# A change to a kernel

A Trainium2 kernel in raw Bass. Each change is traced through the code before it is run; then its result is given, and at the end why.

## The inputs

From the reference program:

~~~python
D_MODEL = 1024
BATCH = 1
SEQ = 256
DEPTH = 1
GLA_HEADS = 4
GLA_DK = 128
GLA_DV = 256
GLA_RANK = 16
GLA_TAU = 16.0
GLA_CHUNK = 64
MOBA_HEADS = 8
MOBA_DH = 64
MOBA_BLOCK = 256
MOBA_TOPK = 3
MOBA_Q_CHUNK = 16
REL_BUCKETS = 32
REL_MAX_DIST = 128
D_FF = 2816
CONV_W = 3
EPS = 1e-6
N_BRANCHES = 2
NEG_INF = -1e30
GLA_QK_W = GLA_HEADS * GLA_DK
GLA_V_W = GLA_HEADS * GLA_DV
MOBA_W = MOBA_HEADS * MOBA_DH
IN_SPLITS = (GLA_QK_W, GLA_QK_W, GLA_V_W, GLA_V_W, GLA_RANK, MOBA_W, MOBA_W, MOBA_W, N_BRANCHES * D_MODEL)
D_IN = 2 * GLA_QK_W + 2 * GLA_V_W + GLA_RANK + 3 * MOBA_W + N_BRANCHES * D_MODEL
D_MIX = D_MODEL
SB_HEADS = 8
SB_HEAD_DIM = 64
SB_WIDTH = SB_HEADS * SB_HEAD_DIM
POOL_WINDOWS = (2, 4, 8, 16)
POOL_GROUPS = len(POOL_WINDOWS)
POOL_WIDTH = D_MIX - SB_WIDTH
POOL_GROUP_DIM = POOL_WIDTH // POOL_GROUPS
IN_PROJ_COLS = 3 * SB_WIDTH + POOL_WIDTH
Q_BLOCK = 128
N_MEM = 256
MEM_HEADS = 4
MEM_HEAD_DIM = D_MODEL // MEM_HEADS
N_EXPERTS = 32
TOP_K = 4
def setup_inputs(seed=0):
    out = dict(first_inputs(seed))
    for name, value in second_inputs(seed + 1).items():
        if name != "x":
            out[name + "_2"] = value
    for name, value in third_inputs(seed + 2).items():
        if name != "x":
            out[name + "_3"] = value
    return out
def setup_inputs(seed=0):
    import zlib
    import numpy as np
    out = dict(_drawn_inputs(seed))
    spreads = {}
    factors = {'g_mem_q_2': 3.033,
     'b_expert_in_2': 5.637,
     'b_expert_out_2': 5.234,
     'l0_ffn1_norm_3': 3.948,
     'l0_a_q_norm_3': 8.0,
     'l0_a_k_norm_3': 8.0,
     'l0_idx_k_norm_3': 4.017,
     'l0_b_q_norm_3': 6.838,
     'l0_b_k_norm_3': 7.09,
     'l0_b_lq1_3': 3.402,
     'l0_b_lk1_3': 4.471,
     'l0_b_subln_3': 5.632,
     'l0_mem_norm_3': 8.0,
     'l0_mem_src_norm_3': 8.0,
     'l0_mem_q_norm_3': 8.0,
     'l0_mem_k_norm_3': 8.0,
     'l0_ffn2_norm_3': 7.668,
     'l1_ffn1_norm_3': 8.0,
     'l1_mix_norm_3': 8.0,
     'l1_c_q_norm_3': 8.0,
     'l1_c_k_norm_3': 8.0,
     'l1_c_rel_bias_3': 2.872,
     'l1_mem_norm_3': 8.0,
     'l1_mem_src_norm_3': 8.0,
     'l1_mem_q_norm_3': 8.0,
     'l1_mem_k_norm_3': 8.0,
     'l1_ffn2_norm_3': 28.255}
    for name, (base, spread) in spreads.items():
        noise = np.random.default_rng([zlib.crc32(name.encode()), seed]).standard_normal(out[name].shape)
        drawn = base * np.exp(spread * noise) if base else spread * noise
        out[name] = jnp.asarray(drawn.astype(out[name].dtype))
    for name, factor in factors.items():
        out[name] = (out[name] * factor).astype(out[name].dtype)
    return out
~~~

## The kernel

This version passes the check below. Parts that the changes do not touch are left out, as marked.

~~~python
import math
from contextlib import ExitStack
import numpy as np
import concourse.bass as bass
from concourse import mybir
F32 = mybir.dt.float32
ALU = mybir.AluOpType
ACT = mybir.ActivationFunctionType
AX_X = mybir.AxisListType.X
P = 128
T = 256
D = 1024
KT = D // P
CH = 4096
SLOTS = 5
NEG = -1e30
FF = 2816
FT = FF // P
E = 32
LOT = 64
# ... lines 21 to 26 left out
    at, out = 0, {}
# ... lines 28 to 62 left out
def constants():
# ... lines 64 to 75 left out
    first = np.arange(16)
# ... lines 77 to 91 left out
def up_pairs(a, b):
    n = a.shape[1] // 256
    a, b = (w.reshape(KT, P, n, 256).transpose(2, 1, 0, 3) for w in (a, b))
    return np.concatenate([a, b], 3).reshape(n, P, CH)
def columns(w):
    n = w.shape[1] // 512
    return w.reshape(KT, P, n, 512).transpose(2, 1, 0, 3).reshape(n, P, CH)
def rows(w):
# ... lines 100 to 105 stand in the diff
    w = f("w_in")[0]
# ... lines 107 to 113 stand in the diff
        w1 = f("w_expert_in_2")[0, e]
# ... lines 115 to 121 stand in the diff
            misc = np.concatenate([ik, ik, iw, np.zeros((D, 512 - 136), w.dtype)], 1)
            out += [columns(x) for x in (aq, bq, ak, bk, av, bv, misc, iq)]
# ... lines 124 to 130 stand in the diff
def small_of(a):
    s = np.zeros((P, N_SMALL), np.float32)
    f = lambda n: np.asarray(a[n])
# ... lines 134 to 161 left out
class Banks:
    def __init__(self, filled, emptied):
        self.filled, self.emptied = filled, emptied
        self.fills, self.of = [0] * 8, {}
    def begin(self, pe, key, bank):
        n = self.fills[bank]
        if n:
            pe.wait_ge(self.emptied[bank], n)
        self.fills[bank] += 1
        self.of[key] = (bank, n)
        return bank
    def skip(self, bank, times):
        self.fills[bank] += times
    def wait_filled(self, eng, key):
        bank, n = self.of[key]
        eng.wait_ge(self.filled[bank], n + 1)
        return bank
    def wait_emptied(self, eng, key):
        bank, n = self.of[key]
        eng.wait_ge(self.emptied[bank], n + 1)
def build(nc, stream, small_d, const_d, onehot_d, x_d, mem2_d, mem3_d, b_down_d, tables_d, out_d):
    n_chunks = stream.shape[0]
    with ExitStack() as ctx:
        def sb(name, cols, parts=P):
            return ctx.enter_context(nc.sbuf_tensor(f"sb_{name}", [parts, cols], F32))
        W = [sb(f"weights{s}", CH) for s in range(SLOTS)]
        X, H, SQ = sb("x", KT * T), sb("h", KT * T), sb("squares", KT * T)
        Q, K, O, R = sb("q", KT * T), sb("k", KT * T), sb("o", KT * T), sb("r", KT * T)
        V = sb("v", 3072)
        A = sb("a", 8192)
# ... lines 192 to 196 left out
        PS = [ctx.enter_context(nc.psum_tensor(f"ps{b}", [P, 512], F32)) for b in range(8)]
        sems = {}
        def sem(name):
            if name not in sems:
                sems[name] = ctx.enter_context(nc.semaphore(name))
            return sems[name]
        banks = Banks([sem(f"bank{b}_filled") for b in range(8)], [sem(f"bank{b}_emptied") for b in range(8)])
        loaded = [sem(f"slot{s}_loaded") for s in range(SLOTS + 1)]
# ... lines 205 to 211 left out
        def tile(buf, i, n=1):
            return buf[:, i * T:(i + n) * T]
        def tiles(buf, n, first=0):
            return [tile(buf, first + i) for i in range(n)]
# ... lines 216 to 223 left out
        MOE_FIRST = 35 + 14
        MOE_CHUNKS = 6
        def full(name, src, gain, dst, eps=eps6):
# ... lines 227 to 261 left out
        late(dict(full("l0_n1", X, lambda i: BOTH_GAINS[:, 8 + i:9 + i], H, eps_both),
                  first=dict(name="n_final2", gain=gain_of("g_final"), eps=eps5, then=1e-6)))
# ... lines 264 to 281 left out
        def half(buf, first, h, lo=0, n=T):
# ... lines 283 to 316 left out
        GLA = dict(EP=A[:, 4096:5120], EN=A[:, 5120:6144], KE=A[:, 6144:7168], KTOK=A[:, 7168:8192],
                   LOGA=SQ[:, 0:1024], T1=SQ[:, 1024:2048], ALR=O[0:33, 0:T], AT=TR[:, :])
        STATE = [None, R[:, 0:1024], R[:, 1024:2048], A[:, 5120:6144]]
# ... lines 320 to 325 stand in the diff
        def stick(h, kind):
            at = (4 * (h % 2) + kind) * 512
            return A[:, at:at + STICK]
# ... lines 329 to 335 left out
        PAIR = 2 * LOT
# ... lines 337 to 342 left out
        PAIR_CHUNKS = [(s, c) for c in range(MOE_CHUNKS) for s in range(2)]
# ... lines 344 to 346 left out
        MULTIPLIED = [(0, 0), (1, 0), (3, 1), (1, 1)]
        TURNED = [(2, 1), (0, 1), (3, 2), (0, 2)]
        RESULT = [(2, 2), (1, 2)]
        GATES_TURNED = (0, 3)
        class Lots:
# ... lines 352 to 354 left out
            def sem(self, name):
                return sem(f"{self.tag}_{name}")
            def fill(self, i, bank, k):
                return i * PAIR_FILLS[bank] + (self.base[bank] + k)
            def wait_filled(self, eng, i, fill):
                eng.wait_ge(self.filled[fill[0]], self.fill(i, *fill) + 1)
            def wait_emptied(self, eng, i, fill):
                eng.wait_ge(self.emptied[fill[0]], self.fill(i, *fill) + 1)
# ... lines 363 to 370 left out
        SCORE, LEFT, LAM = A[:, 6144:6656], A[:, 6656:7168], A[:, 7168:7296]
# ... lines 372 to 378 stand in the diff
            chunk = [0]
            pending = [0]
            ring = [0]
            norm_count, squares_count = [0], [0]
            half_used = [None]
            last_load, sevens = [None], [0]
            def mm(out, lhsT, rhs, start, stop, skip=False):
                ins = pe.matmul(out, lhsT, rhs, start=start, stop=stop, skip_group_check=skip)
                if pending[0]:
                    pending[0] = 0
                    ins.then_inc(released, 1)
                    return None
                return ins
            def next_chunk():
                c = chunk[0]
                chunk[0] += 1
                moe_end = MOE_FIRST + MOE_CHUNKS * E
                if c < MOE_FIRST:
                    slot, nth = c % SLOTS, c // SLOTS
                else:
                    slot = (c - moe_end) % SLOTS
                    nth = (c - moe_end) // SLOTS + loads_before_tail[slot]
                pe.wait_ge(loaded[slot], 16 * (nth + 1))
                last_load[0] = (slot, nth)
                return W[slot]
            def end_chunk():
                pending[0] = 1
# ... lines 406 to 490 left out
            def down(name, src, before={}, between={}, ready=lambda k: None):
                n = len(src)
                for i in range(4):
                    banks.begin(pe, (name, i), 4 + i)
                for c in range(-(-n // 4)):
                    w = next_chunk()
                    if c in before:
                        before[c]()
                    ks = range(4 * c, min(4 * c + 4, n))
                    if 4 * c + 4 < n:
                        order = [(k, m) for k in ks for m in range(KT)]
                    else:
                        order = [(k, 2 * i + m) for i in range(4) for k in ks for m in range(2)]
                    for k, m in order:
                        if m == 0:
                            ready(k)
                        ins = mm(PS[4 + m // 2][:, (m % 2) * T:(m % 2 + 1) * T],
                                 w[:, (k % 4) * D + m * P:(k % 4) * D + (m + 1) * P], src[k],
                                 k == 0 and m % 2 == 0, k == n - 1, True)
                        if k == n - 1 and m % 2:
                            ins.then_inc(banks.filled[4 + m // 2], 1)
                        if k in between and m == KT - 1:
                            between[k]()
                    end_chunk()
# ... lines 515 to 633 left out
            def values(name, a, h, probs, ready):
# ... lines 635 to 638 left out
                for m in range(-(-dh // P)):
                    for s in range(2):
                        w = min(dh, P)
                        skip = P if "causal" in a and s == 1 else 0
# ... lines 643 to 655 stand in the diff
                                                 for i, part in enumerate(("common", "second", "fifth", "fourth"))]
                def raw(k_half, n_half):
                    return lambda k, m: w[:, (4 * k_half + k) * 512 + n_half * T + m * P:(4 * k_half + k) * 512 + n_half * T + m * P + P]
                def combined(t):
                    return lambda k, m: t[:, k * T + m * P:k * T + m * P + P]
                def tokens(t_half, k_half):
                    return lambda k: H[:, (4 * k_half + k) * T + t_half * P:(4 * k_half + k) * T + t_half * P + P]
                def summed(s):
                    return lambda k: s[:, k * P:(k + 1) * P]
                def product(b, weights, moving, begins=False, ends=False):
                    for m in range(2):
                        for k in range(4):
                            ins = mm(PS[b][:, m * P:(m + 1) * P], weights(k, m), moving(k), begins and m == k == 0,
                                     ends and k == 3, True)
                    return ins
# ... lines 671 to 677 stand in the diff
                product(common, combined(t2), summed(s2)).then_inc(sem("products"), 1)
                product(fourth, combined(t4), tokens(1, 1), begins=True, ends=True).then_inc(banks.filled[fourth], 1)
                pe.wait_ge(sem("kept"), 3 * g + 2)
                product(fifth, raw(1, 1), summed(s4), ends=True).then_inc(banks.filled[fifth], 1)
# ... lines 682 to 687 stand in the diff
                fm(name, tiles(H, 8), 1, pairs=True, norm=f"{l}_n{nth}", between={0: lambda: late_sums(f"{l}_n{nth}")})
                for c in range(1, BY_SEVEN):
# ... lines 690 to 696 stand in the diff
                dh, per_unit = a["dh"], 1 if l == "b2" else 2
                n_tiles = 4 * dh // P
                O_tiles, weights = tiles(O, n_tiles), [None]
                def query(u):
                    fm_unit(f"{name}_q", tiles(H, 8), u, qn if u == 0 else None)
# ... lines 702 to 728 left out
                def onward(ks):
# ... lines 730 to 736 left out
                    w, last = weights[0], ks[-1] == n_tiles - 1
# ... lines 738 to 886 left out
            down("branch_a", tiles(O, 8))
            banks.wait_emptied(pe, ("moba", "out", 3))
            down("branch_b", tiles(Q, 4))
            down("w_out", tiles(GATES, 8), ready=lambda k: pe.wait_ge(sem("mixed"), k // 2 + 1))
            begin_norm("n_ffn")
# ... lines 892 to 898 stand in the diff
            tm("v2", h, 1)
            fm("u2", h, 1)
# ... lines 901 to 934 left out
            down("w_out2", tiles(O[:, 4 * T:], 4) + tiles(O, 4),
                 before={0: lambda: norm_done(pe, "n_pool"), 1: lambda: norm_done(pe, "n_sb")},
# ... lines 937 to 990 left out
                def begin(fill):
                    pe.wait_ge(L.emptied[fill[0]], L.fill(i, *fill))
                    return PS[fill[0]]
                def weights():
                    n = used[0]
                    used[0] += 1
                    slot = moe_order[n % MOE_CHUNKS]
                    pe.wait_ge(L.loaded[slot], (i * 2 + (n // MOE_CHUNKS + L.loaded_base[slot] + 1)) * 16)
                    return moe_slots[slot]
# ... lines 1000 to 1081 left out
                pe.wait_ge(sem("more_steps"), 1)
                pe.matmul(PS[0][0:E, 0:2], C("strict")[0:E, 0:E], MORE[:, 8:10], start=True, stop=True
                          ).then_inc(sem("more_sums"), 1)
                pe.wait_ge(sem("more_steps"), 2)
# ... lines 1086 to 1182 left out
        def _(act):
            steps = [0]
            def link(ins):
                steps[0] += 1
                ins.then_inc(sem("act_steps"), 1)
                act.wait_ge(sem("act_steps"), steps[0])
# ... lines 1189 to 1191 left out
            def copy(key, dst, src=lambda b: PS[b][:, :], func=ACT.Copy, scale=1.0):
                b = banks.wait_filled(act, key)
                act.activation(dst, src(b), func, scale=scale).then_inc(banks.emptied[b], 1)
# ... lines 1195 to 1230 left out
            def late_root(name):
# ... lines 1232 to 1234 left out
                act.activation(n.get("factors", RSTD)[:, cols], PS[b][:, cols], ACT.Sqrt, bias=n["eps"],
                               scale=n["inv"]).then_inc(banks.emptied[b], 1)
            def first_root(name):
                n = NORMS[name]
                b = banks.wait_filled(act, (n["first"]["name"], 0))
                act.activation(RSTD_X[:, :], PS[b][:, 0:T], ACT.Sqrt, bias=n["first"]["eps"],
                               scale=n["inv"]).then_inc(banks.emptied[b], 1)
            def token_factors(name):
                act.wait_ge(sem("factors"), LATE[name] + 1)
            def exps(slot, b, causal, factor=None):
                for t in range(2):
                    cols = keys(causal, t)
                    ins = act.activation(ex(slot)[:, cols], PS[b][:, cols], ACT.Exp, bias=stat("nmax", slot)[:, t:t + 1],
                                         scale=factor[:, t:t + 1] if factor is not None else 1.0,
# ... lines 1249 to 1270 left out
            def softmax_pairs(name, fill=lambda p: None):
                n = ATT[name]["heads"] // 2
                for p in range(n + 3):
# ... lines 1274 to 1287 left out
                    if p >= 3:
                        copy((name, "out", p - 3), PAIRED[name](p - 3), lambda b: PS[b][:, 0:T])
            def copy_out(name, a, h):
                dh = a["dh"]
# ... lines 1292 to 1298 stand in the diff
                late_root(f"{l}_n{nth}")
# ... lines 1300 to 1305 left out
                def gate(c):
                    act.wait_ge(sem(f"{name}_scaled"), c)
                    if c >= 2:
                        act.wait_ge(sem(f"{name}_act"), 2 * (c - 1))
                    act.activation(TR[:, (c % 2) * 512:(c % 2 + 1) * 512], EX[:, 0:512], ACT.Silu
                                   ).then_inc(sem(f"{name}_silu"), 1)
                for c in range(1, BY_SEVEN):
# ... lines 1313 to 1329 left out
                        banks.wait_emptied(act, (name, "fifth", c - 1))
# ... lines 1331 to 1336 stand in the diff
                               ACT.Silu).then_inc(sem("conv_silu"), 1)
            def memory(l, qn, before):
                name = "mem2" if l == "b2" else f"{l}_mem"
                squares_only(qn, before)
                late_root(qn)
                if l != "b2":
                    squares_only(f"{l}_nmq", x_ready(f"{name}_q"))
                    b = banks.wait_filled(act, (f"{l}_nmq", 0))
                    act.activation(RQ, PS[b][:, 0:8], ACT.Sqrt, bias=NORMS[f"{l}_nmq"]["eps"],
                                   scale=1.0).then_inc(banks.emptied[b], 1)
# ... lines 1347 to 1354 left out
            squares_only("n_mix", lambda eng, part: eng.wait_ge(sem("x_loaded"), 16))
            act.wait_ge(sem("const_loaded"), 16)
            late_root("n_mix")
            for t in range(2):
                b = banks.wait_filled(act, ("z", t))
                t1 = GLA["T1"][:, t * 512:(t + 1) * 512]
# ... lines 1361 to 1381 left out
            def in_place(name, buf, u, func):
                banks.wait_emptied(act, (name, u))
                act.activation(tile(buf, 2 * u, 2), tile(buf, 2 * u, 2), func).then_inc(sem(f"{name}_act"), 1)
# ... lines 1385 to 1394 left out
            for j in range(FT):
                if j in (3, 9):
                    name = {3: "n_memkv2", 9: "n_mem3"}[j]
                    squares_only(name, lambda eng, part: eng.wait_ge(sem(f"{name}_loaded"), 16))
# ... lines 1399 to 1401 left out
                if j >= 2:
                    act.wait_ge(sem("conv_act"), j - 1)
                for m in range(2):
                    c = m * FT + j
                    act.activation(EX[:, (j % 2) * 512 + m * T:(j % 2) * 512 + (m + 1) * T],
                                   SCALED[:, (j % 2) * 512 + m * T:(j % 2) * 512 + (m + 1) * T],
                                   ACT.Identity, bias=S("conv_b", c, c + 1), scale=S("conv_w2", c, c + 1)
                                   ).then_inc(sem("conv_own"), 1)
# ... lines 1410 to 1415 stand in the diff
            token_factors("n_mix2")
# ... lines 1417 to 1419 left out
            for i in range(8 + 1):
                if i < 8:
                    b = banks.wait_filled(act, ("sb_z", i))
                    t1 = stick(i, 0)
# ... lines 1424 to 1427 left out
                    act.activation(t1, t1, ACT.Ln, bias=1.0).then_inc(sem("sb_softplus"), 1)
# ... lines 1429 to 1488 left out
            for l in ("l0", "l1"):
# ... lines 1490 to 1498 left out
                if l == "l0":
# ... lines 1500 to 1529 left out
                    squares("l0_nsub", lambda eng, part: [banks.wait_emptied(eng, ("diff", "out", 2 * part + q)) for q in range(2)])
# ... lines 1531 to 1537 left out
                before = x_ready(f"{l}_ffn2_down")
        @block.vector
        def _(dve):
            steps = [0]
            def link(ins):
# ... lines 1543 to 1549 stand in the diff
                dve.wait_ge(sem("dve_more_steps"), more_steps[0])
            def norm_out(name):
# ... lines 1552 to 1558 left out
                        ins = dve.scalar_tensor_tensor(out=n["dst"][:, i * T:(i + 1) * T], in0=n["src"][:, i * T:(i + 1) * T],
                                                       scalar=n["gain"](i), in1=tile(SQ, i // n["group"]),
                                                       op0=ALU.mult, op1=ALU.mult)
                        if i % 2 or i == n["n"] - 1:
                            ins.then_inc(sem("norm_results"), 1)
            def add_part(name, i, scale=1.0):
                b = banks.wait_filled(dve, (name, i))
                dve.scalar_tensor_tensor(out=tile(X, 2 * i, 2), in0=PS[b][:, :], scalar=scale, in1=tile(X, 2 * i, 2),
                                         op0=ALU.mult, op1=ALU.add).then_inc(banks.emptied[b], 1)
            def add_x(name, scale=1.0):
                for i in range(4):
                    add_part(name, i, scale)
            def late_norm(name, x_part, meanwhile=lambda: None):
                n = NORMS[name]
                def add_squares(part):
                    dve.wait_ge(sem("norm_squares"), squares_number[name] + part + 1)
                    if part:
                        if "first" in n:
                            dve.tensor_tensor(tile(R, 0, 2), tile(R, 0, 2), tile(R, 2 * part, 2), ALU.add)
                        link(dve.tensor_tensor(tile(SQ, 0, 2), tile(SQ, 0, 2), tile(SQ, 2 * part, 2), ALU.add))
                for part in range(4):
                    x_part(part)
                    for i in (2 * part, 2 * part + 1):
                        ins = dve.tensor_scalar(tile(n["dst"], i), tile(n["src"], i), n["gain"](i), None, ALU.mult)
                    ins.then_inc(sem("norm_results"), 1)
                    if part:
                        add_squares(part - 1)
                add_squares(3)
                if "first" in n:
                    dve.tensor_tensor(tile(R, 0), tile(R, 0), tile(R, 1), ALU.add)
                    link(dve.tensor_tensor(tile(SQ, 0), tile(SQ, 0), tile(SQ, 1), ALU.add))
                    dve.scalar_tensor_tensor(out=tile(SQ, 0), in0=tile(R, 0), scalar=n["first"]["then"], in1=tile(SQ, 0),
                                             op0=ALU.mult, op1=ALU.add).then_inc(sem("squares_summed"), 1)
                else:
                    dve.tensor_tensor(tile(SQ, 0), tile(SQ, 0), tile(SQ, 1), ALU.add).then_inc(sem("squares_summed"), 1)
                meanwhile()
                banks.wait_emptied(dve, (name, 0))
                cols = slice(T if name == "n_moe" else 0, T + 2)
                dve.reciprocal(RSTD[:, cols], RSTD[:, cols]).then_inc(sem("factors"), 1)
                dve.wait_ge(sem("factors"), LATE[name] + 1)
# ... lines 1599 to 1611 left out
                    ins = dve.scalar_tensor_tensor(out=tile(n["dst"], i), in0=tile(n["src"], i), scalar=n["gain"](i),
                                                   in1=RSTD_X[:, :], op0=ALU.mult, op1=ALU.mult)
# ... lines 1614 to 1622 left out
            def x_added_part(name, scale=1.0):
                def part(i):
                    add_part(name, i, scale)
                    banks.wait_emptied(dve, (name, i))
                return part
# ... lines 1628 to 1684 left out
            def sum_tokens():
                part = lambda t, k: H[:, :].rearrange("p (k t) -> p k t", t=T)[:, 4 * k:4 * k + 4, t * P:(t + 1) * P]
                s1, s2, s3, s4 = [s.rearrange("p (k t) -> p k t", t=P) for s in TOKEN_SUMS]
                done = sem("tokens_summed")
                for dst, a, b, op in ((s1, part(1, 0), part(1, 1), ALU.add), (s2, s1, part(0, 0), ALU.subtract),
                                      (s3, part(0, 0), part(1, 0), ALU.subtract), (s4, part(0, 1), s2, ALU.subtract)):
                    token_steps[0] += 1
                    dve.tensor_tensor(dst, a, b, op).then_inc(done, 1)
                    dve.wait_ge(done, token_steps[0])
            def combine(name, c):
                slot, nth = seven_at[name, c]
# ... lines 1696 to 1708 stand in the diff
                    norm_done(dve, f"{l}_n{nth}")
                    sum_tokens()
                    combine(name, 1)
                late_norm(f"{l}_n{nth}", x_part, prepare)
                for j in range(2):
                    scale_pair((name, j), EX[:, j * 512:j * 512 + 512])
                for j in range(2):
                    dve.wait_ge(sem(f"{name}_silu"), j + 1)
                    dve.tensor_tensor(tile(A, j), TR[:, j * T:(j + 1) * T], EX[:, j * 512 + T:j * 512 + 2 * T],
                                      ALU.mult).then_inc(sem(f"{name}_act"), 1)
                by_tile = lambda ap: ap.rearrange("p (m t) -> p m t", m=2)
                gates, ups = EX[:, 0:512], EX[:, 512:1024]
                def add(key, kept, dst, t):
                    b, _ = banks.of[key]
                    return dve.tensor_tensor(by_tile(dst)[:, :, t * P:(t + 1) * P], by_tile(PS[b][:, 0:T]), by_tile(kept), ALU.add)
                for c in range(1, BY_SEVEN):
# ... lines 1725 to 1730 stand in the diff
                    b = banks.wait_filled(dve, (name, "second", c))
                    dve.wait_ge(sem("kept"), 3 * g + 1)
                    add((name, "second", c), KEPT[0], gates, 0).then_inc(banks.emptied[b], 1)
                    b = banks.wait_filled(dve, (name, "fifth", c))
                    dve.wait_ge(sem("kept"), 3 * g + 3)
                    add((name, "fifth", c), KEPT[2], ups, 0).then_inc(banks.emptied[b], 1)
# ... lines 1737 to 1739 left out
                    add((name, "common", c), KEPT[1], ups, 1).then_inc(banks.emptied[b], 1)
                    banks.wait_emptied(dve, (name, "common", c))
                    factor = FACTOR.unsqueeze(1).broadcast_to([P, 2, T])
                    dve.tensor_tensor(by_tile(gates), by_tile(gates), factor, ALU.mult).then_inc(sem(f"{name}_scaled"), 1)
                    link(dve.tensor_tensor(by_tile(ups), by_tile(ups), factor, ALU.mult))
# ... lines 1745 to 1750 stand in the diff
                if l == "b2":
# ... lines 1752 to 1766 left out
            late_norm("n_mix", lambda part: dve.wait_ge(sem("x_loaded"), 16))
# ... lines 1768 to 1772 left out
            dve.memset(GLA["ALR"][32:33, :], 1.0).then_inc(banks.emptied[b], 1)
# ... lines 1774 to 1795 left out
            at = GLA["AT"].rearrange("p (n i) -> p n i", i=P)
# ... lines 1797 to 1839 left out
            def convolve(j):
# ... lines 1841 to 1843 left out
                for k, s in ((1, 1), (0, 2)):
                    for m in range(2):
                        c = m * FT + j
                        last = dve.scalar_tensor_tensor(out=e[:, m * T + s:(m + 1) * T], in0=u[:, m * T:(m + 1) * T - s],
# ... lines 1848 to 1851 left out
                last.then_inc(sem("conv_summed"), 1)
                dve.wait_ge(sem("conv_silu"), j + 1)
                dve.tensor_tensor(tile(A, j), TR[:, (j % 2) * T:(j % 2 + 1) * T], e[:, T:2 * T], ALU.mult
                                  ).then_inc(sem("conv_act"), 1)
            late_norm("n_ffn", x_added_part("w_out"))
            for j in range(FT + 1):
                if j < FT:
                    if j >= 2:
                        dve.wait_ge(sem("conv_act"), j - 1)
# ... lines 1861 to 1865 left out
                if 9 <= j <= 12:
# ... lines 1867 to 1875 stand in the diff
            scale_units("u2", R, range(2))
            for u in range(2):
                banks.wait_emptied(dve, ("u2", u))
            src = R[:, 0:4 * T]
            g4 = lambda ap: ap.rearrange("p (g t) -> p g t", t=T)
            bufs = [POOLED, POOL_B]
            for i in range(4):
                sh = 1 << i
                dst = bufs[i % 2]
                s4, d4 = g4(src), g4(dst)
# ... lines 1886 to 1895 left out
            dve.tensor_tensor(POOLED, POOLED, R[:, 0:4 * T], ALU.subtract).then_inc(sem("pooled"), 1)
            for i in range(8 + 2):
                if i < 8:
# ... lines 1899 to 1902 left out
                    t1, ls = stick(i, 0), stick(i, 1)
# ... lines 1904 to 2018 left out
            with dve.If(dve.value_load(NUMS[0:1, 0:1]) > LOT):
# ... lines 2020 to 2027 left out
                dve.tensor_reduce(m(8), m(1, len(lots)), AX_X, ALU.add).then_inc(sem("more_steps"), 1)
# ... lines 2029 to 2042 left out
                dve.tensor_scalar(MORE_E, MORE_E, C("row")[0:E, :], None, ALU.mult).then_inc(sem("more_steps"), 1)
# ... lines 2044 to 2060 left out
                more_lots.wait_filled(dve, MORE_LOTS // 2 - 1, GATES_TURNED)
            first_lots_pair(LAST_PAIR)
# ... lines 2063 to 2069 stand in the diff
                scale_units(f"{l}_k", K, range(1, 4))
                norm_out(f"{l}_nk")
# ... lines 2072 to 2077 left out
                if l == "l0":
                    dve.tensor_tensor(LAM[:, 0:64], S("lam", 0, 64), S("lam", 64, 128), ALU.mult)
                    link(dve.tensor_tensor(LAM[:, 64:128], S("lam", 128, 192), S("lam", 192, 256), ALU.mult))
                    dve.tensor_reduce(ST[:, 22:24], LAM.rearrange("p (a b) -> p a b", a=2), AX_X, ALU.add).then_inc(sem("lam_sums"), 1)
# ... lines 2082 to 2086 left out
                    dve.tensor_tensor(tile(R, 4), PS[b][:, 0:T], FACTOR, ALU.mult).then_inc(banks.emptied[b], 1)
# ... lines 2088 to 2091 left out
                    ins.then_inc(banks.emptied[b], 1)
# ... lines 2093 to 2095 left out
                if l == "l0":
# ... lines 2097 to 2122 left out
                    for i in range(4 + 1):
                        for m in range(2 if i else 0):
                            banks.wait_emptied(dve, ("diff", "logits", i - 1, m))
                        if i:
                            first, second = 2 * i - 2, 2 * i - 1
# ... lines 2128 to 2142 left out
                        for m in range(2 if i < 4 else 0):
                            b = banks.wait_filled(dve, ("diff", "logits", i, m))
                            slot = 2 * i + m
# ... lines 2146 to 2162 left out
                else:
                    softmax_pairs("band", lambda p: memory_keys(l, (p - 3) // 2) if p in (3, 5) else None)
# ... lines 2165 to 2172 stand in the diff
                sp.dma_start(dst, stream[c]).then_inc(loaded[slot], 16)
            sp.dma_start(small[:, 0:ALL_GAINS], small_d[:, 0:ALL_GAINS]).then_inc(sem("gains_loaded"), 16)
            sp.dma_start(X[:, :], x_d).then_inc(sem("x_loaded"), 16)
            load(0, 0, W[0][:, :])
# ... lines 2177 to 2188 left out
            at = lambda n: MOE_FIRST + PAIR_CHUNKS[n][0] * MOE_CHUNKS + PAIR_CHUNKS[n][1]
            for n in range(2 * MOE_CHUNKS):
                slot = moe_order[n % MOE_CHUNKS]
# ... lines 2192 to 2198 left out
            def load_pair(i):
                for n in range(2 * MOE_CHUNKS):
                    slot = moe_order[n % MOE_CHUNKS]
# ... lines 2202 to 2207 left out
            with sp.If(sp.value_load(NUMS[0:1, 0:1]) > LOT):
# ... lines 2209 to 2211 left out
                with sp.Fori(0, MORE_LOTS // 2) as i:
                    lot_experts = [sp.value_load(NUMS[0:1, bass.ds(i * 2 + (1 + s), 1)], min_val=0, max_val=E - 1)
                                   for s in range(2)]
                    for n, (s, c) in enumerate(PAIR_CHUNKS):
                        slot = moe_order[n % MOE_CHUNKS]
# ... lines 2217 to 2234 left out
        def _(pool):
            pool.wait_ge(sem("x_loaded"), 16)
            pool.dma_start(REV[:, :], onehot_d[:, 2 * TAB:2 * TAB + P]).then_inc(sem("onehot_loaded"), 16)
            pool.dma_start(A[:, 0:3 * TAB], onehot_d).then_inc(sem("onehot_loaded"), 16)
# ... lines 2239 to 2249 left out
            def store():
                pool.dma_start(out_d, X[:, :]).then_inc(sem("stored"), 16)
# ... lines 2252 to 2258 left out
            pool.dma_start(Y_TOK[0:E, :], b_down_d).then_inc(sem("b_down_loaded"), 16)
# ... lines 2260 to 2266 stand in the diff
                pool.dma_start(H[:, :], mem3_d).then_inc(sem(f"{l}_mem_loaded"), 16)
            x_added(pool, "l1_ffn2_down")
# ... lines 2269 to 2290 left out
~~~

## The check

Each version is built for the chip and then run in the instruction-level simulator with its race detector on. The run must end, and the outputs must be finite and agree with the reference within bounds. A version can fail by a data race, a semaphore race, a deadlock, NaN or inf, wrong values, a read of memory that it has not written, or a refusal by the build. The simulator fills memory that was never written with NaN and refuses most reads of bytes that still belong to an earlier tile. The race detector takes semaphore waits and drains, with what follows from them, as order. Queue order serves between TensorE's matmuls and transposes, except in the row-tile case below; on another engine it does not order a compute instruction's write after an earlier compute instruction's read, whatever the distance. It also counts as data races, when nothing orders them, two engines on one PSUM bank and 32-partition quadrant, reads included; two matmuls from different row tiles of one tiling mode into one bank and quadrant; and two Pool instructions in which different Q7 cores both read or both write the same 16 partitions, the cores being counted from each operand's start partition. A wait on an engine's compute instruction covers its earlier compute instructions. Most reads of SBUF or PSUM bytes last written under another tensor's name are refused, padding included.

## Change 1, to the kernel above

~~~diff
--- before.py
+++ after.py
@@ -100,6 +100,10 @@
     k = -(-w.shape[0] // 512) * 512
     w = np.concatenate([w, np.zeros((k - w.shape[0], D), w.dtype)], 0)
     return w.reshape(k // 512, 4, P, D).transpose(0, 2, 1, 3).reshape(-1, P, CH)
+def rows_22(w):
+    w = w.reshape(FT, P, D)
+    w = np.concatenate([w[:18], np.zeros((2, P, D), w.dtype), w[18:]], 0)
+    return rows(w.reshape(-1, D))
 def stream_of(a):
     f = lambda n: np.asarray(a[n])
     out = []
@@ -107,7 +111,7 @@
     qa, ka, va, ra, alr, qb, kb, vb, gates = np.split(w, np.cumsum([512, 512, 1024, 1024, 16, 512, 512, 512]), 1)
     out += [columns(x) for x in (qa, ka, va, qb, kb, vb, ra, gates)]
     out += [rows(f("w_branch_gla")[0]), rows(f("w_branch_moba")[0]), rows(f("w_out")[0])]
-    out += [up_pairs(f("w_up")[0][:, :FF], f("w_up")[0][:, FF:]), rows(f("w_down")[0])]
+    out += [up_pairs(f("w_up")[0][:, :FF], f("w_up")[0][:, FF:]), rows_22(f("w_down")[0])]
     out += [columns(f("w_in_2")[0]), columns(f("w_mem_kv_2")[0]), rows(f("w_out_2")[0])[::-1],
             columns(f("w_mem_q_2")[0]), rows(f("w_mem_o_2")[0])]
     for e in range(E):
@@ -115,7 +119,7 @@
         out += [up_pairs(w1[:, :D], w1[:, D:]), rows(f("w_expert_out_2")[0, e])]
     for l in ("l0", "l1"):
         g = lambda n: f(f"{l}_{n}_3")
-        out += [up_pairs(g("ffn1_wg"), g("ffn1_wu")), rows(g("ffn1_wd"))]
+        out += [up_pairs(g("ffn1_wg"), g("ffn1_wu")), rows_22(g("ffn1_wd"))]
         w = g("w_in")
         if l == "l0":
             aq, ak, av, iq, ik, iw, bq, bk, bv = np.split(w, np.cumsum([512, 512, 512, 512, 64, 8, 512, 512]), 1)
@@ -124,7 +128,7 @@
         else:
             out += [columns(w)]
         out += [columns(g("mem_wkv")), rows(g("w_out")), columns(g("mem_wq")), rows(g("mem_wo"))]
-        out += [up_pairs(g("ffn2_wg"), g("ffn2_wu")), rows(g("ffn2_wd"))]
+        out += [up_pairs(g("ffn2_wg"), g("ffn2_wu")), rows_22(g("ffn2_wd"))]
     return np.concatenate(out, 0)
 def feature_major(x):
     return np.ascontiguousarray(x.T.reshape(KT, P, T).transpose(1, 0, 2).reshape(P, KT * T))
@@ -320,6 +324,11 @@
         GATES = A[:, 4096:8192]
         def x_added(eng, name):
             for i in range(4):
+                x_part_added(eng, name, i)
+        def x_part_added(eng, name, i):
+            if name in DOWNS:
+                banks.wait_emptied(eng, (name, 4 if i < 2 else 3))
+            else:
                 banks.wait_emptied(eng, (name, i))
         SCALED = Q[:, 0:1024]
         STICK = T + P
@@ -372,7 +381,12 @@
         COMBINED = [(Q[:, 0:1024], Q[:, 1024:2048], K[:, 0:1024]), (K[:, 1024:2048], O[:, 0:1024], O[:, 1024:2048])]
         TOKEN_SUMS, KEPT = [V[:, i * 512:(i + 1) * 512] for i in range(4)], [V[:, (8 + i) * T:(9 + i) * T] for i in range(4)]
         BY_SEVEN = FT // 2
-        seven_at, seven_number = {}, {}
+        seven_at, seven_number, combined_number = {}, {}, {}
+        DOWN_TILES = [range(4 * c, 4 * c + 4) for c in range(4)] + [range(16, 18), range(18, 22)]
+        DOWNS = ["w_down", "l0_ffn1_down", "l0_ffn2_down", "l1_ffn1_down", "l1_ffn2_down"]
+        DOWN_BANK = {1: 4, 5: 5, 2: 6, 6: 7, 4: 3, 3: 1, 7: 2}
+        ACT_SUMS = [R[:, i * 1024:(i + 1) * 1024] for i in range(2)]
+        PARTIAL = [V[:, 2048:2560], V[:, 2560:3072]]
         block = ctx.enter_context(nc.Block())
         @block.tensor
         def _(pe):
@@ -643,13 +657,12 @@
                         ins = mm(PS[b][base:base + w, m * T + skip:(m + 1) * T], a["v"](h, s)[:, m * P:m * P + w],
                                  probs[:, s * T:(s + 1) * T - skip], s == 0, s == 1 or "causal" in a, "causal" in a)
                 ins.then_inc(banks.filled[b], 1)
-            def acted(name):
-                return {c: lambda c=c: pe.wait_ge(sem(name), min(4 * c + 4, FT)) for c in range(-(-FT // 4))}
             def seven_products(name, c):
                 g = sevens[0]
                 sevens[0] += 1
                 w = next_chunk()
                 seven_at[name, c], seven_number[name, c] = last_load[0], g
+                n_combined = combined_number[name, c] = len(combined_number)
                 t1, t2, t4 = COMBINED[c % 2]
                 s1, s2, s3, s4 = TOKEN_SUMS
                 common, second, fifth, fourth = [banks.begin(pe, (name, part, c), 4 * (c % 2) + i)
@@ -671,7 +684,7 @@
                 product(common, raw(0, 0), tokens(0, 0), begins=True).then_inc(sem("products"), 1)
                 if c == 1:
                     pe.wait_ge(sem("tokens_summed"), 4 * (g // (BY_SEVEN - 1) + 1))
-                pe.wait_ge(sem("combined"), 4 * g + 4)
+                pe.wait_ge(sem("combined"), 4 * n_combined + 4)
                 product(fifth, combined(t1), summed(s1), begins=True).then_inc(sem("products"), 1)
                 product(second, raw(1, 0), tokens(0, 1), begins=True, ends=True).then_inc(banks.filled[second], 1)
                 pe.wait_ge(sem("kept"), 3 * g + 1)
@@ -682,6 +695,44 @@
                 pe.wait_ge(sem("kept"), 3 * g + 3)
                 product(common, raw(0, 1), summed(s3), ends=True).then_inc(banks.filled[common], 1)
                 end_chunk()
+            def down_seven(name, ready):
+                for c, tiles_ in enumerate(DOWN_TILES):
+                    w = next_chunk()
+                    seven_at[name, c] = last_load[0]
+                    n_combined = combined_number[name, c] = len(combined_number)
+                    half_n, first, last = len(tiles_) // 2, c == 0, c == len(DOWN_TILES) - 1
+                    pe.wait_ge(sem(ready), tiles_[-1] + 1)
+                    t1, t2, t4 = COMBINED[(c + 1) % 2]
+                    s1, s2, s3, s4 = [ACT_SUMS[c % 2][:, i * T:(i + 1) * T] for i in range(4)]
+                    def raw(k_half, n_half):
+                        at = lambda k, m: (k_half * half_n + k) * D + n_half * 512 + m * P
+                        return lambda k, m: w[:, at(k, m):at(k, m) + P]
+                    def combined(t):
+                        return lambda k, m: t[:, k * 512 + m * P:k * 512 + m * P + P]
+                    def tokens(t_half, k_half):
+                        at = lambda k: (tiles_[0] + k_half * half_n + k) * T + t_half * P
+                        return lambda k: A[:, at(k):at(k) + P]
+                    def summed(s):
+                        return lambda k: s[:, k * P:(k + 1) * P]
+                    operands = {1: (raw(0, 0), tokens(0, 0)), 2: (raw(1, 0), tokens(0, 1)), 3: (raw(1, 1), summed(s4)),
+                                4: (combined(t4), tokens(1, 1)), 5: (combined(t1), summed(s1)),
+                                6: (combined(t2), summed(s2)), 7: (raw(0, 1), summed(s3))}
+                    for n in (1, 2, 6, 7, 4, 5, 3) if last else (1, 2, 5, 6, 4, 3, 7):
+                        b = banks.begin(pe, (name, n), DOWN_BANK[n]) if first else DOWN_BANK[n]
+                        weights, moving = operands[n]
+                        if n not in (1, 2):
+                            pe.wait_ge(sem("combined"), 4 * n_combined + 4)
+                            pe.wait_ge(sem("acts_summed"), 4 * (DOWNS.index(name) * len(DOWN_TILES) + c + 1))
+                        for m in range(4):
+                            for k in range(half_n):
+                                ins = mm(PS[b][:, m * P:(m + 1) * P], weights(k, m), moving(k), first and m == k == 0,
+                                         last and k == half_n - 1, True)
+                        if last:
+                            ins.then_inc(banks.filled[b], 1)
+                    if not last:
+                        ins.then_inc(sem("down_chunks"), 1)
+                    end_chunk()
+                ring[0] += -ring[0] % 4
             def swiglu(l, nth):
                 name = f"{l}_ffn{nth}"
                 begin_norm(f"{l}_n{nth}")
@@ -690,7 +741,7 @@
                     seven_products(name, c)
                     if c == 1 and "first" in NORMS[f"{l}_n{nth}"]:
                         first_sums(f"{l}_n{nth}")
-                down(f"{name}_down", tiles(A, FT), before=acted(f"{name}_act"))
+                down_seven(f"{name}_down", f"{name}_act")
             def memory(l, qn, q_chunks):
                 name = "mem2" if l == "b2" else f"{l}_mem"
                 a = ATT[name]
@@ -892,7 +943,7 @@
             fm("conv", h, FT // 2, pairs=True, norm="n_ffn",
                between={0: lambda: late_sums("n_ffn"), 6: lambda: source_sums("n_memkv2"),
                         12: lambda: source_sums("n_mem3")})
-            down("w_down", tiles(A, FT), before=acted("conv_act"))
+            down_seven("w_down", "conv_act")
             begin_norm("n_mix2")
             fm("q2", h, 1, norm="n_mix2", between={0: lambda: late_sums("n_mix2")})
             fm("k2", h, 1, between={1: lambda: first_sums("n_mix2")})
@@ -1292,7 +1343,7 @@
                 base = 64 * (h % 2) if dh == 64 else 0
                 copy((name, "out", h), a["out"](h), lambda b: PS[b][base:base + min(dh, P), 0:-(-dh // P) * T])
             def x_ready(name):
-                return lambda eng, part: banks.wait_emptied(eng, (name, part))
+                return lambda eng, part: x_part_added(eng, name, part)
             def swiglu(l, nth, before):
                 name = f"{l}_ffn{nth}"
                 squares_only(f"{l}_n{nth}", before)
@@ -1331,6 +1382,7 @@
                     keep(2, common)
                     copy((name, "fourth", c), KEPT[3], lambda b: PS[b][:, 0:T])
                 gate(BY_SEVEN - 1)
+                copy((f"{name}_down", 1), PARTIAL[0])
             def conv_silu(j):
                 act.wait_ge(sem("conv_summed"), j + 1)
                 act.activation(TR[:, (j % 2) * T:(j % 2 + 1) * T], EX[:, (j % 2) * 512:(j % 2) * 512 + T],
@@ -1410,6 +1462,7 @@
                 if j >= 1:
                     conv_silu(j - 1)
             conv_silu(FT - 1)
+            copy(("w_down", 1), PARTIAL[0])
             squares_only("n_mix2", x_ready("w_down"))
             late_root("n_mix2")
             first_root("n_mix2")
@@ -1543,7 +1596,7 @@
                 steps[0] += 1
                 ins.then_inc(sem("dve_steps"), 1)
                 dve.wait_ge(sem("dve_steps"), steps[0])
-            more_steps, token_steps = [0], [0]
+            more_steps, token_steps, act_steps = [0], [0], [0]
             def link_more(ins):
                 more_steps[0] += 1
                 ins.then_inc(sem("dve_more_steps"), 1)
@@ -1696,13 +1749,70 @@
                 dve.wait_ge(loaded[slot], 16 * (nth + 1))
                 part = lambda k, n: W[slot][:, :].rearrange("p (k n) -> p k n", n=512)[:, 4 * k:4 * k + 4, n * T:(n + 1) * T]
                 t1, t2, t4 = [t.rearrange("p (k n) -> p k n", n=T) for t in COMBINED[c % 2]]
-                done, g = sem("combined"), seven_number[name, c]
+                combine_parts(part, t1, t2, t4, combined_number[name, c])
+            def combine_parts(part, t1, t2, t4, g):
+                done = sem("combined")
                 dve.tensor_tensor(t1, part(0, 1), part(0, 0), ALU.subtract).then_inc(done, 1)
                 dve.tensor_tensor(part(0, 1), part(1, 1), part(0, 1), ALU.subtract).then_inc(done, 1)
                 dve.wait_ge(done, 4 * g + 1)
                 dve.tensor_tensor(t2, part(1, 1), t1, ALU.subtract).then_inc(done, 1)
                 dve.wait_ge(done, 4 * g + 3)
                 dve.tensor_tensor(t4, part(1, 0), t2, ALU.subtract).then_inc(done, 1)
+            def down_sums(name, c, acts):
+                tiles_ = DOWN_TILES[c]
+                half_n = len(tiles_) // 2
+                slot, nth = seven_at[name, c]
+                dve.wait_ge(loaded[slot], 16 * (nth + 1))
+                weights = W[slot][:, 0:len(tiles_) * D].rearrange("p (k n) -> p k n", n=D)
+                t1, t2, t4 = [t[:, 0:half_n * 512].rearrange("p (k n) -> p k n", n=512) for t in COMBINED[(c + 1) % 2]]
+                combine_parts(lambda k, n: weights[:, k * half_n:(k + 1) * half_n, n * 512:(n + 1) * 512], t1, t2, t4,
+                              combined_number[name, c])
+                dve.wait_ge(sem(acts), tiles_[-1] + 1)
+                tokens = A[:, tiles_[0] * T:(tiles_[-1] + 1) * T].rearrange("p (k t) -> p k t", t=T)
+                part = lambda t, k: tokens[:, k * half_n:(k + 1) * half_n, t * P:(t + 1) * P]
+                s1, s2, s3, s4 = [ACT_SUMS[c % 2][:, i * T:i * T + half_n * P].rearrange("p (k t) -> p k t", t=P) for i in range(4)]
+                done = sem("acts_summed")
+                for dst, a, b, op in ((s1, part(1, 0), part(1, 1), ALU.add), (s2, s1, part(0, 0), ALU.subtract),
+                                      (s3, part(0, 0), part(1, 0), ALU.subtract), (s4, part(0, 1), s2, ALU.subtract)):
+                    act_steps[0] += 1
+                    dve.tensor_tensor(dst, a, b, op).then_inc(done, 1)
+                    dve.wait_ge(done, act_steps[0])
+            def down_rest(name, acts):
+                chunks = len(DOWN_TILES)
+                for c in range(1, chunks):
+                    if c > 1:
+                        dve.wait_ge(sem("down_chunks"), (chunks - 1) * DOWNS.index(name) + c - 1)
+                    down_sums(name, c, acts)
+            def seven_added(name, scale=1.0):
+                quarter = lambda t, n: tile(X, 4 * n, 4).rearrange("p (m t) -> p m t", t=T)[:, :, t * P:(t + 1) * P]
+                by_tile = lambda ap: ap.rearrange("p (m t) -> p m t", t=P)
+                u2, u3 = PARTIAL
+                def ps(n):
+                    return by_tile(PS[banks.wait_filled(dve, (name, n))][:, :])
+                def emptied(ins, n):
+                    return ins.then_inc(banks.emptied[DOWN_BANK[n]], 1)
+                def add(x, term):
+                    return dve.scalar_tensor_tensor(out=x, in0=term, scalar=scale, in1=x, op0=ALU.mult, op1=ALU.add)
+                def part(i):
+                    if i == 0:
+                        banks.wait_emptied(dve, (name, 1))
+                        link(add(quarter(0, 0), by_tile(u2)))
+                        emptied(add(quarter(0, 0), ps(2)), 2)
+                        emptied(dve.tensor_tensor(by_tile(u2), ps(6), by_tile(u2), ALU.add), 6)
+                        banks.wait_emptied(dve, (name, 6))
+                        emptied(dve.tensor_tensor(by_tile(u3), ps(7), by_tile(u2), ALU.add), 7)
+                        banks.wait_emptied(dve, (name, 7))
+                        link(add(quarter(1, 0), by_tile(u3)))
+                        emptied(add(quarter(1, 0), ps(4)), 4)
+                    if i == 2:
+                        add(quarter(1, 1), by_tile(u3))
+                        link(add(quarter(0, 1), by_tile(u2)))
+                        add(quarter(1, 1), ps(5))
+                        emptied(add(quarter(0, 1), ps(5)), 5)
+                        banks.wait_emptied(dve, (name, 5))
+                        emptied(add(quarter(0, 1), ps(3)), 3)
+                    x_part_added(dve, name, i)
+                return part
             def swiglu(l, nth, x_part):
                 name = f"{l}_ffn{nth}"
                 def prepare():
@@ -1725,6 +1835,8 @@
                     g = seven_number[name, c]
                     if c + 1 < BY_SEVEN:
                         combine(name, c + 1)
+                    else:
+                        down_sums(f"{name}_down", 0, f"{name}_act")
                     if c == 3 and "first" in NORMS[f"{l}_n{nth}"]:
                         first_norm(f"{l}_n{nth}")
                     dve.wait_ge(sem(f"{name}_act"), 2 * c)
@@ -1745,6 +1857,7 @@
                     dve.wait_ge(sem(f"{name}_silu"), 2 + c)
                     dve.tensor_tensor(tile(A, 2 * c, 2), TR[:, (c % 2) * 512:(c % 2 + 1) * 512], ups, ALU.mult
                                       ).then_inc(sem(f"{name}_act"), 2)
+                down_rest(f"{name}_down", f"{name}_act")
             def memory(l, qn, x_part):
                 name = "mem2" if l == "b2" else f"{l}_mem"
                 late_norm(qn, x_part)
@@ -1867,9 +1980,12 @@
                     source_norm("n_memkv2", j - 9)
                 if j == 14:
                     source_factors("n_mem3", RSTD_M)
+                if j == FT - 1:
+                    down_sums("w_down", 0, "conv_act")
                 if j:
                     convolve(j - 1)
-            late_norm("n_mix2", x_added_part("w_down"))
+            down_rest("w_down", "conv_act")
+            late_norm("n_mix2", seven_added("w_down"))
             scale_units("q2", Q, range(2), 0.125)
             first_norm("n_mix2")
             scale_units("k2", R[:, 4 * T:], range(2))
@@ -2063,7 +2179,7 @@
             x_part = x_added_part("moe")
             for l in ("l0", "l1"):
                 swiglu(l, 1, x_part)
-                late_norm(f"{l}_nmix", x_added_part(f"{l}_ffn1_down", 0.5))
+                late_norm(f"{l}_nmix", seven_added(f"{l}_ffn1_down", 0.5))
                 scale_units(f"{l}_q", Q, range(4))
                 scale_units(f"{l}_k", K, [0])
                 norm_out(f"{l}_nq")
@@ -2165,8 +2281,9 @@
                 norm_out(f"{l}_nmk")
                 memory(l, f"{l}_nmem", x_added_part(f"{l}_w_out"))
                 swiglu(l, 2, x_added_part(f"{l}_mem_o"))
-                x_part = x_added_part(f"{l}_ffn2_down", 0.5)
-            add_x("l1_ffn2_down", 0.5)
+                x_part = seven_added(f"{l}_ffn2_down", 0.5)
+            for i in range(4):
+                x_part(i)
         @block.sync
         def _(sp):
             def load(c, slot, dst):
@@ -2260,7 +2377,7 @@
             for l in ("l0", "l1"):
                 n = {"l0": 1, "l1": 2}[l]
                 load_bias(n, {"l0": T5_HEADS, "l1": BAND_HEADS}[l],
-                          lambda: [banks.wait_filled(pool, (f"{l}_ffn1_down", i)) for i in range(4)])
+                          lambda: banks.wait_filled(pool, (f"{l}_ffn1_down", 3)))
                 for name, units in (("iq", 2),) if l == "l0" else (("l1_v", 4),):
                     for u in range(units):
                         banks.wait_filled(pool, (name, u))
~~~

### Trace

1. The diff in its order.
 - `rows_22` pads w_down/ffn_wd with two zero tiles before tile 18.
 - `x_part_added` waits on key 4 or 3 for names in `DOWNS`.
 - New constants: `DOWN_TILES`, `DOWN_BANK` (banks 1 to 7), `ACT_SUMS` in R, `PARTIAL` in V[2048:3072], `combined_number`.
 - PE: `acted` goes; the `combined` wait is renumbered; `down_seven` arrives with `down_chunks`, `acts_summed` and a ring round-up.
 - ACT copies product 1 to `PARTIAL[0]` (twice in the code).
 - DVE: `combine_parts`, `down_sums`, `down_rest`, `seven_added`, and their calls in swiglu, conv and the tail.
 - Pool waits on key 3 only before `load_bias`.

2. Stream layout. FT = 22; 18 + 2 + 4 = 24 tiles give 6 chunks, as ceil(22/4) = 6 did, so `MOE_FIRST` keeps its meaning. Chunk 4 holds tiles 16, 17, 0, 0 and chunk 5 holds 18..21, matching `DOWN_TILES`. With half_n = 1 in chunk 4, raw(1,0) starts at column 1024, which is tile 17. The padding is never read.

3. Algebra. s1 = A10+A11, s2 = s1-A00, s3 = A00-A10, s4 = A01-s2; t1 = B01-B00, t3 = B11-B01 in place, t2 = B11-t1, t4 = B10-t2. C00 = P1+P2; U2 = P1+P6; U3 = U2+P7; C10 = U3+P4; C11 = U3+P5; C01 = U2+P5+P3. `part(0)` and `part(2)` add exactly these, scaling only the terms added to X. P7 uses raw(0,1), overwritten with t3, after the `combined` wait. `quarter(t, n)` is tiles 4n..4n+3, token half t; PSUM columns m*128 match "p (m t)". The values agree.

4. PSUM groups. start is true only at first chunk, m = k = 0. That clears the bank's bits, so m = 1..3 overwrite and later chunks add, as the Trainium skill's PSUM page states for flag 0. Each product owns one bank, so no other start clears it between chunks. Output is 4*128 = 512 fp32, one bank.

5. Can `mm` return None where `.then_inc` is applied? Only the first matmul after `end_chunk` does. The incremented one is the last of seven products, or of a product with at least four matmuls, so it is never that first one.

6. Numbering. PE assigns `combined_number` 0..5 for w_down, then for l0_ffn1 10 units, 6 down chunks, and so on. DVE calls in the same order: down_sums(0) at j = 21, down_rest 1..5, then combine(1..10), down_sums(0) at c = 10, the rest. `4*n+4` matches four increments each. `acts_summed` reaches 4*(6*idx+c+1). `down_chunks` gains 5 per down; DVE waits 5*idx + c - 1, so c = 2 waits for chunk 0 and c = 5 for chunk 3.

7. Buffer reuse. Chunk c uses COMBINED[(c+1)%2]. Chunk 0 uses [1], last read by seven unit 9, whose fills DVE awaited in iteration 9. Chunk 1 uses [0], last read by unit 10, awaited in iteration 10. Chunk 2 reuses [1] and ACT_SUMS[0] after chunk 0 is counted. In the conv path, chunk 1 writes Q[0:1024] = SCALED: ACT's reads precede its silu through `conv_own`/`conv_summed`, and convolve(21) waits `conv_silu` 22, which follows `conv_summed` and so covers DVE's own reads too. Closed.

8. `combine_parts`: the second op writes part(0,1), which the first still may read, with no wait between. Both ops walk that operand with one identical pattern on one in-order engine. The previous text has the same pair and satisfied the detector; here the shapes become [P, half_n, 512], again equal in both ops. Nothing distinguishes it; the residual doubt is small.

9. Weight slots. DVE writes W after `loaded`; PE reads raw(0,0) and raw(1,0) early, disjoint from part(0,1). `released` comes from the first matmul of the next chunk, behind the `combined` wait, so a reload cannot pass DVE. Down chunk 5 needs down chunk 0 released, which the first matmul of chunk 1 gives. No cycle.

10. Deadlock at the first chunk. At c = 10, `down_sums` wants act >= 4, while earlier iterations left 20. At j = 21 it wants conv_act >= 4, given by convolve(0..3). In the ffn path PE wants banks 1, 2, 3: unit 10's; 1 and 2 are emptied in DVE's iteration 10 after down_sums, which needs nothing of PE's down, and 3 by ACT's copy of `fourth`. PE's chunk 5 wants act 22, issued before down_rest. Closed.

11. PARTIAL[0] is KEPT[0..1]. ACT writes it after gate(10), which waited `scaled` 10; DVE's reads of KEPT[0] and KEPT[1] come before that increment. PARTIAL[1] is KEPT[2..3], read by DVE adds with linked waits since. ACT's next keeps follow its wait on key 3, which follows DVE's last PARTIAL read. Closed.

12. R against the squares of n_mix2, whose "first" form uses R. PE's last chunk runs 1, 2, 6, 7, 4, 5, 3, so parts 0 and 1 may start while products 5 and 3 still read ACT_SUMS[1] = R[1024:2048]. DVE adds tile(R, 2*part, 2), so parts 0 and 1 occupy R[0:1024]; parts 2 and 3 wait key 3, filled after all products. Disjoint or ordered.

13. `seven_added` order. add(quarter(0,0), u2) is linked before its second add; u2 is rewritten after that link; u3 follows the wait on 6. In part 2, the link covers both first adds, and the wait on 5 precedes the add of ps(3). Each op has one PSUM input. Key 4 covers tiles 0..3; key 3 covers tiles 4..7. The tail calls all four parts before Pool's store, whose waits use the same keys.

14. Pool's single wait on key 3: product 3 is PE's last, so A, R and W reads are finished; DVE's A reads precede `acts_summed`. If the left-out `load_bias` targeted V[2048:] it would matter, but its destination is not printed. Likewise whether K, O or R holds the mem2 source during conv is left out, as are the lot fill bases.

15. Forecast: no printed line breaks. The riskiest new access is the R overlap in step 12, closed by the key 3 wait together with product 3 being last; residual risk lies in unseen tenants of K, O and R during conv.

Verdict before the run: it passes the check (chance of passing: 70 in 100).

### Result

The version passed the check. It also gave the right result on a Trainium2 chip.

## Why change 1 passed

A near version was refused by the build:

~~~text
AssertionError: tensor_tensor: in0 and in1 cannot both be in PSUM; an instruction reads at most one non-scalar input from PSUM (copy one to SBUF first)
  line 1590, in build: @block.vector
  line 1986, in _: late_norm("n_mix2", seven_added("w_down"))
  line 1631, in late_norm: x_part(part)
  line 1798, in part: emptied(dve.tensor_tensor(by_tile(u2), ps(6), by_tile(PS[DOWN_BANK[1]][:, :]), ALU.add), 6)
~~~

From that version to this one:

~~~diff
--- before.py
+++ after.py
@@ -328,5 +328,5 @@
         def x_part_added(eng, name, i):
             if name in DOWNS:
-                eng.wait_ge(sem(f"{name}_added"), i + 1)
+                banks.wait_emptied(eng, (name, 4 if i < 2 else 3))
             else:
                 banks.wait_emptied(eng, (name, i))
@@ -1383,4 +1383,5 @@
                     copy((name, "fourth", c), KEPT[3], lambda b: PS[b][:, 0:T])
                 gate(BY_SEVEN - 1)
+                copy((f"{name}_down", 1), PARTIAL[0])
             def conv_silu(j):
                 act.wait_ge(sem("conv_summed"), j + 1)
@@ -1462,4 +1463,5 @@
                     conv_silu(j - 1)
             conv_silu(FT - 1)
+            copy(("w_down", 1), PARTIAL[0])
             squares_only("n_mix2", x_ready("w_down"))
             late_root("n_mix2")
@@ -1794,13 +1796,13 @@
                 def part(i):
                     if i == 0:
-                        link(add(quarter(0, 0), ps(1)))
+                        banks.wait_emptied(dve, (name, 1))
+                        link(add(quarter(0, 0), by_tile(u2)))
                         emptied(add(quarter(0, 0), ps(2)), 2)
-                        emptied(dve.tensor_tensor(by_tile(u2), ps(6), by_tile(PS[DOWN_BANK[1]][:, :]), ALU.add), 6)
+                        emptied(dve.tensor_tensor(by_tile(u2), ps(6), by_tile(u2), ALU.add), 6)
                         banks.wait_emptied(dve, (name, 6))
                         emptied(dve.tensor_tensor(by_tile(u3), ps(7), by_tile(u2), ALU.add), 7)
                         banks.wait_emptied(dve, (name, 7))
-                        emptied(add(quarter(1, 0), by_tile(u3)), 1)
-                        banks.wait_emptied(dve, (name, 1))
-                        emptied(add(quarter(1, 0), ps(4)), 4).then_inc(sem(f"{name}_added"), 2)
+                        link(add(quarter(1, 0), by_tile(u3)))
+                        emptied(add(quarter(1, 0), ps(4)), 4)
                     if i == 2:
                         add(quarter(1, 1), by_tile(u3))
@@ -1809,5 +1811,5 @@
                         emptied(add(quarter(0, 1), ps(5)), 5)
                         banks.wait_emptied(dve, (name, 5))
-                        emptied(add(quarter(0, 1), ps(3)), 3).then_inc(sem(f"{name}_added"), 2)
+                        emptied(add(quarter(0, 1), ps(3)), 3)
                     x_part_added(dve, name, i)
                 return part
~~~

The easiest place to break it is the vector engine's U2 sum, P1 + P6. Both products come out of the tensor engine into PSUM: bank 4 for product 1 and bank 7 for product 6.

The line that keeps it right is ACT's `copy(("w_down", 1), PARTIAL[0])`, with its twin `copy((f"{name}_down", 1), PARTIAL[0])`. It moves product 1 to SBUF. `banks.wait_emptied(dve, (name, 1))` then orders DVE behind that copy. So `emptied(dve.tensor_tensor(by_tile(u2), ps(6), by_tile(u2), ALU.add), 6)` has one PSUM input.

The near version wrote `ps(6), by_tile(PS[DOWN_BANK[1]][:, :])`. Its message names that line: "in0 and in1 cannot both be in PSUM". The rule comes from the message and from the Trainium skill's page on PSUM. That page adds that trn2 reads the second PSUM input as zeros with no error, so on a chip U2 would likely lose P1 (not run).

The other operands hold too: every other add takes at most one `ps(n)`, and its other input is in SBUF.

The trace in hindsight. The forecast was right. Step 13 decided it with "Each op has one PSUM input", though it did not name ACT's copy as what makes this so; step 11 orders that copy behind the earlier reads of `KEPT`, and no step names DVE's wait on key 1, which orders the sum behind the copy.

Read literally, that sentence of step 13 is too strong: four of the adds, those of `by_tile(u2)` or `by_tile(u3)` to X, have no PSUM input, so it should say "at most one". 

Recounted: 6 chunks; waits of 5*idx + c - 1; act at 20 before unit 10's last increment; R[0:1024] for parts 0 and 1.

Step 8 rested on the earlier code's acceptance of the same pair, so it was a guess about the detector; the pass settles it for the checker. Steps 14 and 15 left open the tenants of K, O and R during conv, the bias destination and the lot fill bases. The pass shows no fault there in the simulator; the chip's result was right too.

To carry over. When a vector-engine sum takes matmul products straight from PSUM, check for each two-input instruction that at most one non-scalar input is in PSUM, and that a wait orders it behind the copy that moved the other to SBUF.
